# A change to a kernel

A Trainium2 kernel in Tile. Each change is traced through the code before it is run; then its result is given, and at the end why.

## The inputs

From the reference program:

~~~python
D_MODEL = 1024
BATCH = 1
SEQ = 128
DEPTH = 2
DEC_BATCH = 1
DEC_SEQ = 512
PAST_LEN = 128
GRID_W = 64
N_DIRS = 2
D_A = D_MODEL // 4
RW_HEAD = 64
H_A = D_A // RW_HEAD
LORA_W = 64
LORA_A = 64
LORA_G = 128
D_B = D_MODEL // 2
DIFF_DH = 64
H_B = D_B // (2 * DIFF_DH)
D_C = D_MODEL // 4
HY_ORDER = 2
HY_DIRS = 2
HY_BANDS = 16
HY_EMB = 1 + 2 * HY_BANDS
HY_FFN = 64
HY_TARGET = 1e-2
HY_SHORT_PCT = 0.3
HY_LONG_PCT = 1.5
D_FF = 4 * D_MODEL
ROPE_BASE = 10000.0
Q_BLOCK = 128
RMS_EPS = 1e-6
GN_EPS = 64e-5
COL_SIZES = (3 * D_A, 2 * LORA_W, 2 * LORA_A, LORA_G, D_B, D_B, D_B, 3 * D_C)
IN_COLS = sum(COL_SIZES)
kernel_name = 'hybrid_rwkv7_diffattn_hyena_dit_step'
_first_inputs = setup_inputs
_narrow_inputs = setup_inputs
~~~

The reference program's inputs, by name, type and shape:

~~~text
x_prompt: float32 [1, 128, 1024]
x_sample: float32 [1, 512, 1024]
state_rwkv: float32 [1, 2, 2, 4, 64, 64]
cache_k: float32 [1, 2, 128, 4, 2, 64]
cache_v: float32 [1, 2, 128, 4, 128]
c: float32 [1, 1024]
c_ctx: float32 [1024]
w_mod: float32 [2, 1024, 6144]
b_mod: float32 [2, 6144]
g_mix_pre: float32 [2, 1024]
g_mix_post: float32 [2, 1024]
g_ffn_pre: float32 [2, 1024]
g_ffn_post: float32 [2, 1024]
w_in: float32 [2, 1024, 3456]
rwkv_conv: float32 [2, 3, 768]
rwkv_w0: float32 [2, 2, 256]
rwkv_w2: float32 [2, 2, 64, 256]
rwkv_a0: float32 [2, 2, 256]
rwkv_a2: float32 [2, 2, 64, 256]
rwkv_g2: float32 [2, 128, 256]
rwkv_kk: float32 [2, 256]
rwkv_ka: float32 [2, 256]
rwkv_rk: float32 [2, 4, 64]
rwkv_ln_w: float32 [2, 256]
rwkv_ln_b: float32 [2, 256]
diff_lq1: float32 [2, 64]
diff_lk1: float32 [2, 64]
diff_lq2: float32 [2, 64]
diff_lk2: float32 [2, 64]
diff_subln: float32 [2, 128]
hy_conv_w: float32 [2, 3, 768]
hy_conv_b: float32 [2, 768]
hy_w1: float32 [2, 33, 64]
hy_b1: float32 [2, 64]
hy_freq: float32 [2, 64]
hy_w2: float32 [2, 64, 64]
hy_b2: float32 [2, 64]
hy_w3: float32 [2, 64, 1024]
hy_decay: float32 [2, 256]
hy_bias: float32 [2, 2, 256]
w_out: float32 [2, 1024, 1024]
w_ff1: float32 [2, 1024, 4096]
w_ff2: float32 [2, 4096, 1024]
~~~

## The kernel

This version passes the check below. Parts that the changes do not touch are left out, as marked.

~~~python
import math
from contextlib import ExitStack
import numpy as np
import concourse.bass as bass
import concourse.tile as tile
from concourse import mybir
F32 = mybir.dt.float32
F32R = mybir.dt.float32r
F16 = mybir.dt.float16
AF = mybir.ActivationFunctionType
ALU = mybir.AluOpType
AX = mybir.AxisListType
PSUM = bass.MemoryType.PSUM
P = 128
NL = 2
TL = 512
TC = 128
T = TL + TC
NT = T // P
D = 1024
KD = D // P
CW = math.exp(-0.5)
MAGIC = 1.5 * 2.0 ** 23
TWO_PI_HI = 6.28125
TWO_PI_LO = 2.0 * math.pi - 6.28125
V_GMP, V_GFP, V_RCONV, V_W0, V_A0, V_KK, V_KA, V_RK, V_LNW, V_LNB = 0, 8, 16, 34, 38, 42, 44, 46, 48, 50
V_HCONV, V_HCB, V_HBIAS, V_SUBLN, V_B1, V_FREQ, V_B2 = 52, 70, 76, 80, 81, 82, 83
NV = 84
def _round12(x):
    m, e = np.frexp(np.asarray(x, np.float64))
    return np.ldexp(np.rint(m * 4096.0) / 4096.0, e)
def _hl(c):
    h = _round12(c)
    return h.astype(np.float32), _round12(c - h).astype(np.float32)
def _consts():
# ... lines 36 to 50 left out
    hs = (f[:, None] // 64 == np.arange(2)[None]).astype(f32)
# ... lines 52 to 64 left out
    cs = np.stack([np.tile(np.cos(ang), (2, 1)), np.tile(np.sin(ang) * sgn, (2, 1))], 1)
# ... lines 66 to 87 left out
    def pack(ms):
        out = []
        for m in ms:
            h, l = _hl(m)
            for q in (h, l):
                out.append(q.reshape(-1, P, q.shape[1]).transpose(1, 0, 2).reshape(P, -1))
        return np.ascontiguousarray(np.stack(out, 1).reshape(P, -1))
# ... lines 95 to 99 left out
class Net:
    def __init__(self, ctx, tc, I, O, dbg=None, nl=NL):
        self.ctx, self.tc, self.nc, self.I, self.O = ctx, tc, tc.nc, I, O
        self.dbg = dbg or {}
        self.nl = nl
        self.n = 0
        self.rr = 0
    def psum(self, c, **kw):
        for nm, n in kw.items():
            self.n += 1
            setattr(self, nm, c.enter_context(self.tc.tile_pool(name=f"{nm}_{self.n}", bufs=n, space=PSUM,
                                                                reuse_waits="tile")))
    def sb(self, c, name, bufs, side=None):
        self.n += 1
        kw = {} if side is None else {"side": side}
        return c.enter_context(self.tc.tile_pool(name=f"{name}_{self.n}", bufs=bufs, reuse_waits="tile", **kw))
    def t(self, pool, shape, dt=F32, tag=None, nm=None, bufs=None):
        self.n += 1
        nm = nm or tag
        kw = {} if bufs is None else {"bufs": bufs}
        return pool.tile(shape, dt, name=f"{nm}_{self.n}", tag=tag, **kw)
    def split(self, h, l, src, he="v", le="v"):
        self.copy(he, h, src)
        eng = {"v": self.nc.vector, "g": self.nc.gpsimd}[le]
        eng.tensor_tensor(out=l, in0=src, in1=h.bitcast(F32), op=ALU.subtract)
    def copy(self, e, out, in_):
        if e == "a":
            self.nc.scalar.copy(out, in_)
        elif e == "v":
            self.nc.vector.tensor_copy(out, in_)
        else:
            self.nc.gpsimd.tensor_copy(out, in_)
    def pairA(self, dt, nm):
        x = self.t(self.pA, [P, 2, T], dt, "A", nm)
        return x[:, 0], x[:, 1]
    def pb2(self, nm="b2"):
        return self.t(self.b2, [P, 2, 512], F32, "b2", nm)
    def phz(self, nm="hz"):
        return self.t(self.hz, [P, 2, 512], F32, "hz", nm)
    def pb1(self, nm="b1"):
        return self.t(self.b1, [P, 512], F32, "b1", nm)
    def pc1(self, nm="c1"):
        return self.t(self.c1, [P, 512], F32, "c1", nm)
    def mm3(self, out, a, b, first, last):
        nc = self.nc
        nc.tensor.matmul(out, a[0], b[0], start=first, stop=False)
        nc.tensor.matmul(out, a[0], b[1], start=False, stop=False)
        nc.tensor.matmul(out, a[1], b[0], start=False, stop=last)
    def load_w(self, src, pool=None):
        nc = self.nc
        r = self.t(self.pwr, [P, 1024], F32, "wr")
        nc.sync.dma_start(r, src)
        if pool is None:
            h = self.t(self.pwh, [P, 1024], F32R, "wh")
            l = self.t(self.pwl, [P, 1024], F32R, "wl")
        else:
            h, l = (self.t(pool, [P, 1024], F32R, tg, bufs=4) for tg in ("sh", "sl"))
        self.rr += 1
        self.split(h, l, r, he="a" if self.rr % 2 else "v", le="g" if self.rr % 3 == 0 else "v")
        return h, l
    def col(self, i, n=1, p0=0, p1=P):
        return self.vec[p0:p1, i:i + n]
    def setup(self):
        nc, tc, ctx, I = self.nc, self.tc, self.ctx, self.I
        ep = lambda *a, **k: ctx.enter_context(tc.tile_pool(*a, **k))
# ... lines 165 to 167 left out
        self.pA = ep(name="A", bufs=8)
# ... lines 169 to 171 left out
        def cload(name, shape, dt=F32):
            x = self.t(pc, shape, dt, name)
            (nc.sync if dt == F32 else nc.gpsimd).dma_start(x, I["k_" + name])
            return x
# ... lines 176 to 197 left out
        nc, I = self.nc, self.I
# ... lines 199 to 225 left out
        nc, I = self.nc, self.I
        ps = self.t(self.pm, [P, 512], F32, self.pmtag, "psmod")
# ... lines 228 to 248 left out
    def mt(self, pool, nm):
        return self.t(pool, [P, T], F32, "S", nm)[:, :512]
    def mod_cols(self, rows, js):
        ps = self.t(self.pm, [P, 512], F32, self.pmtag, "pscol")
        for a, j in enumerate(js):
            for q in range(4):
                o = (a * 4 + q) * 2
                self.nc.tensor.matmul(ps[:, o:o + 2], rows[:, q * P:(q + 1) * P], self.i2[:, j], start=True, stop=True)
        return ps[:, :16].rearrange("p (k c) -> p k c", c=2)
    def mod_scale(self, ps, gi, nm, vec):
        g = self.t(self.pl, [P, KD, 2], F32, nm)
        self.nc.vector.scalar_tensor_tensor(out=g, in0=ps, scalar=1.0,
                                            in1=vec[:, gi:gi + 8].unsqueeze(2).to_broadcast([P, KD, 2]),
                                            op0=ALU.add, op1=ALU.mult)
        return g
    def mod_shift(self, ps, nm):
        s = self.t(self.pl, [P, KD, 2], F32, nm)
        self.nc.vector.tensor_copy(s, ps)
        return s
    def mod_rows(self, rows, js):
        d = self.t(self.pd, [2, 1024], F32, f"grow{self.n}")
        for a, j in enumerate(js):
            self.nc.sync.dma_start(d[:, a * 512:a * 512 + 512], rows[32 * j:32 * j + 2])
        return d
    def mod_gate(self, d, pool):
        out = []
        for c in range(2):
            g = self.t(pool, [P, 1024], F32, f"gate{c}", bufs=1)
            self.nc.sync.dma_start(g, d[c:c + 1].partition_broadcast(P))
            out.append(g.rearrange("p (a b) -> p a b", a=2))
        return out
    def mods(self, l, pool):
        rs = []
        yield from self.mod_group(l, 0, pool, rs)
        self.S1 = self.mod_shift(self.mod_cols(rs[0], (0, 1)), "S1")
        self.G1 = self.mod_scale(self.mod_cols(rs[0], (2, 3)), V_GMP, "G1", self.vecs[l])
        yield
    def mods_late(self, l, pool, out):
        rs = []
        yield from self.mod_group(l, 1, pool, rs)
        d1 = self.mod_rows(rs[0], (0, 1))
        S2 = self.mod_shift(self.mod_cols(rs[0], (2, 3)), "S2")
        yield
        yield from self.mod_group(l, 2, pool, rs)
        G2 = self.mod_scale(self.mod_cols(rs[1], (0, 1)), V_GFP, "G2", self.vecs[l])
        d2 = self.mod_rows(rs[1], (2, 3))
        out += [d1, S2, G2, d2]
        yield
        if l + 1 < self.nl:
            yield from self.mods(l + 1, pool)
    def rstd(self, pool, ss, n, eps, shape, nm="rstd"):
        r = self.t(pool, shape, F32, nm + "m")
        self.nc.gpsimd.tensor_scalar(out=r, in0=ss, scalar1=1.0 / n, scalar2=eps, op0=ALU.mult, op1=ALU.add)
        o = self.t(pool, shape, F32, nm)
        self.nc.gpsimd.tensor_tensor(out=o, in0=r, in1=self.mhalf[:shape[0]].to_broadcast(shape), op=ALU.pow)
        return o
    def denseA(self, src, act, apart=False):
        h, l = self.load_w(src)
        ps = self.pb2("psA")
        def mm(k, i, a, b, hf):
            self.nc.tensor.matmul(ps[:, hf, :320], (h, l)[a][:, k * P:(k + 1) * P],
                                  act[b][k][:, hf * 320:hf * 320 + 320],
                                  start=k == 0 and i == 0, stop=k == KD - 1 and i == 2)
# ... lines 312 to 323 left out
    def denseB(self, pss, srcs, act, order=None):
        n = len(srcs)
        order = order or range(n)
        for q, i in enumerate(order):
            w = self.load_w(srcs[i])
            for j in range(NT):
                self.pairs(pss[j], w, act, i, j, q == 0, q == n - 1)
    def pairs(self, ps, w, act, i, j, first, last):
        for kk in range(2):
            k = 2 * i + kk
            a = (act[0][k][:, j * P:(j + 1) * P], act[1][k][:, j * P:(j + 1) * P])
            b = (w[0][:, kk * 512:kk * 512 + 512], w[1][:, kk * 512:kk * 512 + 512])
            self.mm3(ps, a, b, first and kk == 0, last and kk == 1)
    def five(self):
        x, y = self.pb2("psB"), self.pb2("psB")
        return [x[:, 0], x[:, 1], y[:, 0], y[:, 1], self.pc1("psB1")]
    def dense_apart(self, srcs, act, pool):
        ws = [self.load_w(s, pool) for s in srcs]
        n = len(srcs)
        for j in range(NT):
            ps = self.pb1("psD") if j % 2 else self.pc1("psD")
            for i in range(n):
                self.pairs(ps, ws[i], act, i, j, i == 0, i == n - 1)
            yield j, ps
    def conv(self, u, w0, step, out, bias=None):
        nc = self.nc
        wm, wc, wp = (self.col(w0 + j * step) for j in range(3))
        if bias is None:
            nc.scalar.activation(out, u, AF.Copy, scale=wc)
        else:
            nc.scalar.activation(out, u, AF.Identity, scale=wc, bias=bias)
        for a, b in ((0, TL), (TL, T)):
            nc.vector.scalar_tensor_tensor(out=out[:, a + 1:b], in0=u[:, a:b - 1], scalar=wm, in1=out[:, a + 1:b],
                                           op0=ALU.mult, op1=ALU.add)
            nc.vector.scalar_tensor_tensor(out=out[:, a:b - 1], in0=u[:, a + 1:b], scalar=wp, in1=out[:, a:b - 1],
                                           op0=ALU.mult, op1=ALU.add)
    def h2(self, x):
        return x.rearrange("p (h n) -> p h n", h=2)
    def mm640(self, lhsT, rhs, parts=P):
        ps = self.phz("ps640")
        pairs = lhsT if isinstance(lhsT, list) else [(lhsT, rhs)]
        for hf in range(2):
            for i, (a, b) in enumerate(pairs):
                self.nc.tensor.matmul(ps[:parts, hf, :320], a, b[:, hf * 320:hf * 320 + 320],
                                      start=i == 0, stop=i == len(pairs) - 1)
        return ps[:parts, :, :320]
    def headscale(self, pool, sq, n, eps, fn):
        nc = self.nc
        ps = self.pb1("pshs")
        for j in range(NT):
            nc.tensor.matmul(ps[:, 2 * j:2 * j + 2], sq[:, j * P:(j + 1) * P], self.hsum, start=True, stop=True)
        m = self.t(pool, [P, 2 * NT], F32, "hsm")
        nc.vector.tensor_scalar(out=m, in0=ps[:, :2 * NT], scalar1=1.0 / n, scalar2=eps, op0=ALU.mult, op1=ALU.add)
        r = self.t(pool, [P, 2 * NT], F32, "hsr")
        nc.gpsimd.tensor_tensor(out=r, in0=m, in1=self.mhalf.to_broadcast([P, 2 * NT]), op=ALU.pow)
        rb = sq
        nc.vector.tensor_copy(rb.rearrange("p (j f) -> p j f", f=64), r.unsqueeze(2).to_broadcast([P, 2 * NT, 64]))
        yield
        for a, b in ((0, 384), (384, T)):
            ps = self.pb1("pshb")
            for j in range(a, b, P):
                nc.tensor.matmul(ps[:, j - a:j - a + P], rb[:, j:j + P], self.ident, start=True, stop=True)
            fn(slice(a, b), ps[:, :b - a])
            yield
    def attention(self, l, pool, fill):
        rope = self.t(self.pA, [P, 2, T], F32, "A", "rope")[:, :, :TL]
        self.nc.sync.dma_start(rope, self.I["k_rope"].rearrange("p (a b) -> p a b", a=2))
        heads, units = {}, []
        heads[0] = self.at_head(l, 0, rope, pool)
        stages = (self.at_scores, self.at_values, self.at_out)
        todo = [(h, j) for h in range(4) for j in range(NT)]
        for n in range(len(todo) + 2):
            if n < len(todo):
                h, j = todo[n]
                if j == 2 and h < 3:
                    heads[h + 1] = self.at_head(l, h + 1, rope, pool)
                units.append({"j": j, "h": h, "head": heads[h]})
            for k, f in enumerate(stages):
                if 0 <= n - k < len(todo):
                    f(units[n - k], pool)
            if n >= 16:
                next(fill, None)
    def at_head(self, l, h, rope, pool):
        nc, I = self.nc, self.I
        rot = [(i + 16) % 32 for i in range(32)]
        hs = slice(h * P, (h + 1) * P)
        kk = self.t(self.pA, [P, 2, T], F32, "A", "kk")
        uk, kr = kk[:, 0], kk[:, 1]
        uq = self.t(pool, [P, T], F32, "ql", bufs=1)
        nc.sync.dma_start(uk, self.Qd[4 + h])
        nc.sync.dma_start(uq, self.Qd[h])
        nc.sync.dma_start(kr[:, TL:], I["cache_kT"][l, h])
        vt = self.t(pool, [P, NT + 1, P], F32, "vt")
        nc.sync.dma_start(vt[:, :NT], self.Vd[:, :, hs])
        nc.sync.dma_start(vt[:, NT], I["cache_v"][l][:, hs])
        qp = self.t(self.pA, [P, 2, T], F32, "A", "qp")
        nc.gpsimd.memset(qp[64:, 0], 0.0)
        nc.gpsimd.memset(qp[:64, 1], 0.0)
        for src, isq in ((uk, 0), (uq, 1)):
            sh = self.t(pool, [P, TL], F32, "rsh", bufs=1)
            nc.vector.stream_shuffle(sh, src[:, :TL], rot)
            s2 = sh
            nc.gpsimd.tensor_tensor(out=s2, in0=sh, in1=rope[:, 1], op=ALU.mult)
            cs = self.t(pool, [P, TL], F32, "rcs", bufs=1)
            nc.vector.tensor_tensor(out=cs, in0=src[:, :TL], in1=rope[:, 0], op=ALU.mult)
            if isq:
                for m in range(2):
                    r = slice(64 * m, 64 * m + 64)
                    nc.vector.tensor_tensor(out=qp[r, m, :TL], in0=cs[r], in1=s2[r], op=ALU.add)
                    nc.scalar.copy(qp[r, m, TL:], src[r, TL:])
            else:
                nc.vector.tensor_tensor(out=kr[:, :TL], in0=cs, in1=s2, op=ALU.add)
        yb = self.t(pool, [P, T], F32, "yb", bufs=1)
        return {"uk": uk, "kr": kr, "qp": qp, "vt": vt, "yb": yb}
    def at_scores(self, u, pool):
        nc, H, j = self.nc, u["head"], u["j"]
        lat = j < 4
        nk = u["nk"] = T if lat else TC
        pm = []
        s = self.t(pool, [P, 2], F32, "asum")
        for m in range(2):
            q = H["qp"][:, m, j * P:(j + 1) * P]
            ps = self.t(self.pss, [P, 1024], F32, "pss")
            if lat:
                nc.tensor.matmul(ps[:, :TL], q, H["kr"][:, :TL], start=True, stop=True)
                nc.tensor.matmul(ps[:, TL:T], q, H["kr"][:, TL:], start=True, stop=True)
            else:
                nc.tensor.matmul(ps[:, :TC], q, H["uk"][:, TL:], start=True, stop=True)
            mn = self.t(pool, [P, 1], F32, "amin")
            nc.vector.tensor_reduce(out=mn, in_=ps[:, :nk], axis=AX.X, op=ALU.min)
            pe = self.t((self.pwh, self.pwl)[m], [P, 1024], F32, ("wh", "wl")[m], "pexp")[:, :T]
            nc.scalar.activation(pe[:, :nk], ps[:, :nk], AF.Exp, bias=mn, scale=-1.0, accum_out=s[:, m:m + 1])
            pm.append(pe)
        rc = self.t(pool, [P, 1], F32, "arec")
        nc.vector.reciprocal(rc, s[:, 1:2])
        cf = self.t(pool, [P, 1], F32, "acf")
        nc.vector.scalar_tensor_tensor(out=cf, in0=s[:, 0:1], scalar=rc, in1=self.nlam, op0=ALU.mult, op1=ALU.mult)
        e0 = u["e0"] = self.t(pool, [P, 1], F32, "ae0", bufs=4)
        nc.gpsimd.tensor_tensor(out=e0, in0=s[:, 0:1], in1=s[:, 0:1], op=ALU.mult)
        w = u["w"] = pm[0]
        nc.vector.scalar_tensor_tensor(out=w[:, :nk], in0=pm[1][:, :nk], scalar=cf, in1=w[:, :nk],
                                       op0=ALU.mult, op1=ALU.add)
    def at_values(self, u, pool):
        nc, w, nk, j = self.nc, u["w"], u["nk"], u["j"]
        wt = self.t(self.pwr, [P, 1024], F32, "wr", "awt")[:, :T]
        for i0 in range(0, nk, TL):
            w_ = min(TL, nk - i0)
            pst = self.pb1("pst")
            for i in range(w_ // P):
                nc.tensor.transpose(pst[:, i * P:(i + 1) * P], w[:, i0 + i * P:i0 + (i + 1) * P], self.ident)
            self.copy("a" if i0 or j % 2 else "v", wt[:, i0:i0 + w_], pst[:, :w_])
        pso = self.t(self.pso, [P, 512], F32, "pso")[:, :P]
        for i in range(nk // P):
            v = u["head"]["vt"][:, (i if i < 4 else NT) if j < 4 else 4]
            nc.tensor.matmul(pso, wt[:, i * P:(i + 1) * P], v, start=i == 0, stop=i == nk // P - 1)
        o = u["o"] = self.t(pool, [P, P], F32, "ao")
        nc.scalar.copy(o, pso)
    def at_out(self, u, pool):
        nc, o, j, yb = self.nc, u["o"], u["j"], u["head"]["yb"]
        on = self.t(pool, [P, P], F32, "aon")
        ss = self.t(pool, [P, 1], F32, "ass")
        nc.scalar.activation(on, o, AF.Square, accum_out=ss)
# ... lines 486 to 491 left out
        nc.tensor.transpose(psy, on, self.ident)
        nc.scalar.activation(yb[:, j * P:(j + 1) * P], psy, AF.Copy, scale=self.slw)
        if j == NT - 1:
            nc.sync.dma_start(self.Yd[2 + u["h"]], yb)
    def emit_mix(self, pool, tmp, mix, k):
        y = self.t(tmp, [P, T], F32, "ym")
        self.nc.sync.dma_start(y, self.Yd[k])
        x = self.t(pool, [P, 2, T], F32R, "M", bufs=8)
        self.split(x[:, 0], x[:, 1], y, "a", "g" if k % 3 == 2 else "v")
        mix[0][k], mix[1][k] = x[:, 0], x[:, 1]
        if "mix" in self.dbg:
            self.nc.sync.dma_start(self.dbg["mix"][k], y)
    @staticmethod
    def weave(*gens, back=None):
        gens = list(gens)
        while gens:
            for g in list(gens):
                try:
                    next(g)
                except StopIteration:
                    gens.remove(g)
            if back is not None:
                next(back, None)
    @staticmethod
    def mesh(*gens):
        gens = list(gens)
        while gens:
            for g in list(gens):
                try:
                    next(g)
                    yield
                except StopIteration:
                    gens.remove(g)
    @staticmethod
    def chain(*gens):
        for g in gens:
            yield from g
    def rw_operands(self, l, ur, pool, tmp):
        nc, I = self.nc, self.I
        pk, prw = pool
        ptmp, psm = tmp
        w2, a2 = (self.t(psm, [P, 256], F32, nm, bufs=1) for nm in ("w2", "a2"))
        g2 = self.t(prw, [P, 256], F32, "g2", bufs=1)
        for x, nm in ((w2, "w2"), (a2, "a2"), (g2, "g2")):
            nc.sync.dma_start(x, I[nm][l])
        smask = self.t(psm, [P, 2, NT, P], F16, "smask", bufs=1)
        nc.gpsimd.memset(smask, 1.0)
        nc.gpsimd.memset(smask[:, 0, :, 0:1], 0.0)
        nc.gpsimd.memset(smask[:, 1, :, P - 1:P], 0.0)
        self.npair = 0
        uw, ua, ug0 = ur[6:9]
        ug = self.t(pk, [P, T], F32, "ug", bufs=1)
        nc.scalar.activation(uw, uw, AF.Tanh)
        nc.scalar.activation(ug, ug0, AF.Tanh, scale=0.5)
        nc.vector.tensor_scalar(out=ug, in0=ug, scalar1=0.5, scalar2=0.5, op0=ALU.mult, op1=ALU.add)
        S = lambda nm: self.t(ptmp, [P, T], F32, "S", nm)
        self.rw = [{"ug": ug, "g2": g2} for _ in range(2)]
        def pair(nm):
            self.npair += 1
            if self.npair > 10:
                return self.t(self.pA, [P, 2, T], F32, "A", nm)
            return self.t(self.pA2, [P, 2, T], F32, "A2", nm)
        def start(p):
            w = self.rw[p]
            r, k, v = (ur[2 * i + p] for i in range(3))
            s = S("ksq")
            nc.scalar.activation(s, k, AF.Square, scale=self.col(V_KK + p))
            kk = S("kk")
            vt = self.t(pk, [P, T], F32, "vt")
            w.update(r=r, k=k, v=v, kk=kk, kds=self.t(pk, [P, T], F32, "bon"),
                     vt=vt.rearrange("p (j t) -> p j t", j=NT), s=[None] * 2, done=set())
            yield from self.headscale(psm, s, 0.25, 4e-12, lambda sl, bc: nc.vector.scalar_tensor_tensor(
                out=kk[:, sl], in0=k[:, sl], scalar=self.col(V_KK + p), in1=bc, op0=ALU.mult, op1=ALU.mult))
            yield from self.tokmajor(vt, v)
        def prep(p):
            return [self.rw_prep(l, p, d, self.rw[p], uw, ua, w2, a2, smask, S, pair, prw, psm) for d in range(2)]
        def tail(p):
            w = self.rw[p]
            for d in range(2):
                tok = pair("tok")
                w["s"][d]["tok"] = tok.rearrange("p q (j t) -> p q j t", j=NT)
                for q in range(2):
                    yield from self.tokmajor(tok[:, q], w["s"][d]["BK"][:, q].rearrange("p j t -> p (j t)"))
            kds = w["bon"] = w["kds"]
            nc.vector.scalar_tensor_tensor(out=kds, in0=w["r"], scalar=self.col(V_RK + p), in1=kds,
                                           op0=ALU.mult, op1=ALU.mult)
            yield from self.each640([(self.bones, kds)], lambda sl, ps: nc.vector.tensor_tensor(
                out=kds[:, sl], in0=w["v"][:, sl], in1=ps, op=ALU.mult))
        yield from self.mesh(start(0), start(1))
        yield from self.mesh(*prep(0))
        yield from self.mesh(tail(0), *prep(1))
        yield from tail(1)
    def rw_begin(self, pool, pG):
        nc = self.nc
        self.bp = [self.t(pool, [P, 2, 2, P], F32, f"bp{i}", bufs=1) for i in range(2)]
        for x in self.bp:
            nc.gpsimd.memset(x, 0.0)
        self.nbp = self.ng = 0
        def groups(p):
            ss = self.rw[p]["s"]
            g = [{"ent": [(ss[d], j) for j in ss[d]["order"][a:a + 2]]} for a in (0, 2) for d in range(2)]
            return g + [{"ent": [(ss[0], 4), (ss[1], 4)]}]
        self.gs = [groups(0), groups(1)]
        self.inv = [self.rw_inverse(G, pG, pool, i) for i, G in enumerate(self.gs[0] + self.gs[1])]
        for g in self.inv[:2]:
            for _ in range(2):
                next(g)
                yield
    def rw_scan(self, l, pool, pG, fin, back):
        nc = self.nc
        def one_dir(p, Gs, d):
            for G, idx in ((Gs[d], (0, 1)), (Gs[2 + d], (0, 1)), (Gs[4], (d,))):
                while "tf" not in G:
                    yield
                yield from self.rw_states(l, p, G, idx, w_[p]["vt"], w_[p]["y5"], w_[p]["done"], pool)
            ready[p] += 1
        def finish_when(p):
            while ready[p] < 2:
                yield
            yield from finish(p)
        def inv_at(g, tick):
            for _ in range(tick):
                yield
            yield from g
        def finish(p):
            w = self.rw[p]
            yacc, bon = w["yacc"], w["bon"]
            yc = self.t(fin, [P, T], F32, "yc", bufs=1)
            yield from self.each640([(self.bones, yacc)], lambda sl, ps: nc.vector.scalar_tensor_tensor(
                out=yc[:, sl], in0=ps, scalar=-1.0 / 64, in1=yacc[:, sl], op0=ALU.mult, op1=ALU.add))
            s = yacc
            nc.scalar.activation(s, yc, AF.Square)
            yield from self.headscale(pool, s, 64.0, 64e-5, lambda sl, bc: nc.vector.scalar_tensor_tensor(
                out=yc[:, sl], in0=yc[:, sl], scalar=self.col(V_LNW + p), in1=bc, op0=ALU.mult, op1=ALU.mult))
            nc.vector.scalar_tensor_tensor(out=yc, in0=yc, scalar=self.col(V_LNB + p), in1=bon,
                                           op0=ALU.add, op1=ALU.add)
            yield from self.each640([(w["g2"][:, p * P:(p + 1) * P], w["ug"])], lambda sl, ps: nc.vector.tensor_tensor(
                out=yc[:, sl], in0=yc[:, sl], in1=ps, op=ALU.mult))
            nc.sync.dma_start(self.Yd[p], yc)
        w_, ready = self.rw, [0, 0]
        for p in range(2):
            w_[p]["yacc"] = self.t(fin, [P, T], F32, "yacc")
            w_[p]["y5"] = w_[p]["yacc"].rearrange("p (j t) -> p j t", j=NT)
        gs = self.gs
        actors = [one_dir(p, gs[p], d) for p in range(2) for d in range(2)]
        actors += [inv_at(g, max(4 * i - 2, 0)) for i, g in enumerate(self.inv)]
        self.weave(*actors, finish_when(0), finish_when(1), back=back)
        for _ in back:
            pass
    def each640(self, pairs, fn):
        for hf in range(2):
            sl = slice(hf * 320, hf * 320 + 320)
            ps = self.pb1("ps640")[:, :320]
            for i, (a, b) in enumerate(pairs):
                self.nc.tensor.matmul(ps, a, b[:, sl], start=i == 0, stop=i == len(pairs) - 1)
            fn(sl, ps)
            yield
    def rw_prep(self, l, p, d, w, tw, ua, w2, a2, smask, S, pair, pool, psm):
        nc, I = self.nc, self.I
        r, k, kk, kds = w["r"], w["k"], w["kk"], w["kds"]
        fs = slice(p * P, (p + 1) * P)
        v5 = lambda x: x.rearrange("p (j t) -> p j t", j=NT)
        ds_ = slice(64 * d, 64 * d + 64)
        sw, aa = S("sw"), S("aa")
        nc.scalar.activation(self.h2(sw), self.mm640(w2[ds_, fs], tw[ds_]), AF.Tanh, scale=0.5,
                             bias=self.hb[:, 2 * d + p:2 * d + p + 1])
        yield
        nc.vector.tensor_scalar(out=sw, in0=sw, scalar1=0.5, scalar2=0.5, op0=ALU.mult, op1=ALU.add)
        nc.scalar.activation(self.h2(aa), self.mm640(a2[ds_, fs], ua[ds_]), AF.Tanh, scale=0.5,
                             bias=self.hb[:, 4 + 2 * d + p:5 + 2 * d + p])
        yield
        L = S("L")
        sm = smask[:, d].rearrange("p j t -> p (j t)")
        rev = slice(None) if d == 0 else slice(None, None, -1)
        nc.vector.tensor_tensor_scan(out=L[:, rev], data0=sm[:, rev], data1=sw[:, rev], initial=0.0,
                                     op0=ALU.mult, op1=ALU.add)
        mid, end = (63, 127) if d == 0 else (64, 0)
        yield
        pmid = self.t(pool, [P, NT], F32, "pmid", bufs=4)
        nc.scalar.activation(pmid, v5(L)[:, :, mid], AF.Exp, scale=-CW)
        lm = self.t(psm, [P, NT], F32, "lmid")
        nc.vector.tensor_copy(lm, v5(L)[:, :, mid])
        Lc = L
# ... lines 675 to 677 left out
        ZR = pair("ZR")
        Z, R = ZR[:, 0], ZR[:, 1]
        nc.scalar.activation(R, Lc, AF.Exp, scale=-CW)
        pend = self.t(pool, [P, NT], F32, "pend", bufs=4)
        nc.vector.tensor_copy(pend, v5(R)[:, :, end])
        nc.scalar.activation(Z, sw, AF.Exp, scale=-CW)
        pi = L
        nc.scalar.activation(pi, Lc, AF.Exp, scale=CW)
        nc.vector.scalar_tensor_tensor(out=Z, in0=Z, scalar=-2.0, in1=kk, op0=ALU.mult, op1=ALU.mult)
        nc.gpsimd.tensor_tensor(out=R, in0=R, in1=r, op=ALU.mult)
        yield
        BK = pair("BK")
        nc.vector.scalar_tensor_tensor(out=BK[:, 0], in0=aa, scalar=1.0, in1=kk, op0=ALU.add, op1=ALU.mult)
        nc.vector.tensor_tensor(out=BK[:, 0], in0=BK[:, 0], in1=pi, op=ALU.mult)
        nc.vector.tensor_scalar(out=aa, in0=aa, scalar1=self.hka[:, p:p + 1], scalar2=self.omka[:, p:p + 1],
# ... lines 693 to 703 left out
        s0 = self.t(psm, [P, 64], F32, "s0")
# ... lines 705 to 710 left out
        w["s"][d] = {"d": d, "order": order, "ZR": q4(ZR), "Z": v5(Z), "R": v5(R), "BK": q4(BK), "st": st, "cur": 0,
                "pmid": pmid, "pend": pend}
    def tokmajor(self, out, src):
        for a, b in ((0, 384), (384, T)):
            ps = self.pb1("pstr")
            for j in range(a, b, P):
                self.nc.tensor.transpose(ps[:, j - a:j - a + P], src[:, j:j + P], self.ident)
            self.nc.scalar.copy(out[:, a:b], ps[:, :b - a])
            yield
    def bank4(self, pool, tag):
        return self.t(pool, [P, 512], F32, tag).rearrange("p (u t) -> p u t", u=4)
    def rw_inverse(self, G, pG, pool, ci):
# ... lines 723 to 726 left out
        us = range(4)
# ... lines 728 to 749 left out
        H = lambda nm, bufs, dt=F16: self.t(pG, [P, 4, P], dt, nm, bufs=bufs)
# ... lines 751 to 759 left out
        ps = self.bank4(self.px, "px")
# ... lines 761 to 784 left out
        ps = self.bank4(self.px, "px")
# ... lines 786 to 789 left out
        ps = self.bank4(self.px, "px")
# ... lines 791 to 795 left out
    def rw_states(self, l, p, G, idx, vt, yacc, done, pool):
        nc, O = self.nc, self.O
        gb, gk, tf = G["gb"], G["gk"], G["tf"]
        for i in idx:
# ... lines 800 to 810 left out
            X = self.t(pool, [P, P], F32, "sX")
# ... lines 812 to 816 left out
            SA = self.t(pool, [P, P], F32, "sA")
# ... lines 818 to 854 left out
    def sinp(self, pool, out, x, shape):
        nc = self.nc
        q = self.t(pool, shape, F32, "hs", "hq")
        nc.vector.tensor_scalar(out=q, in0=x, scalar1=1.0 / (2.0 * math.pi), scalar2=MAGIC, op0=ALU.mult, op1=ALU.add)
        nc.vector.tensor_scalar(out=q, in0=q, scalar1=-MAGIC, scalar2=None, op0=ALU.add)
        nc.vector.scalar_tensor_tensor(out=x, in0=q, scalar=-TWO_PI_HI, in1=x, op0=ALU.mult, op1=ALU.add)
        nc.vector.scalar_tensor_tensor(out=x, in0=q, scalar=-TWO_PI_LO, in1=x, op0=ALU.mult, op1=ALU.add)
        nc.vector.tensor_scalar(out=x, in0=x, scalar1=3.14159250, scalar2=-3.14159250, op0=ALU.min, op1=ALU.max)
        nc.scalar.activation(out, x, AF.Sin)
    def hyena_filters(self, l, tp):
        nc, I = self.nc, self.I
# ... lines 866 to 954 left out
        nc.gpsimd.tensor_scalar(out=nrm[:, 4:], in0=nrm[:, 4:], scalar1=1.0 / 128, scalar2=None, op0=ALU.mult)
    def cload(self, pool, shape, src, tag, bufs):
        x = self.t(pool, shape, F32R, tag, bufs=bufs)
        self.nc.gpsimd.dma_start(x, src)
        return x
    def hyena_consts(self, pool):
        f = [self.cload(pool, [P, 1024], self.I["k_dftf"][:, i * 1024:(i + 1) * 1024], f"dftf{i}", 1) for i in range(4)]
        f = [x.rearrange("p (q k c) -> p q k c", q=2, k=2) for x in f]
        self.dftf = {(par, cs): f[2 * par + cs] for par in range(2) for cs in range(2)}
        c = self.cload(pool, [P, 1024], self.I["k_dftc"], "dftc", 1)
        self.dftc = c.rearrange("p (s q c) -> p s q c", s=4, q=2)
    def dft_piece(self, pool, src, par, cs):
        i = par * 2 + cs
        x = self.cload(pool, [P, 1024], self.I[src][:, i * 1024:(i + 1) * 1024], "dft", 4)
        return x.rearrange("p (q k c) -> p q k c", q=2, k=2)
    def long_conv(self, l, o, z, gate, pool, last=False):
        nc = self.nc
        nrm = self.nrm[l]
        H = lambda dt, nm: self.t(pool, [P, 512], dt, "H", nm, bufs=13)
        c2 = lambda x: x.rearrange("p (a c) -> p a c", c=256)
        F = []
        for cs in range(2):
# ... lines 977 to 995 left out
        Z = []
        for cs in range(2):
# ... lines 998 to 1013 left out
        ps = self.pb1("psz")
        for cs in range(2):
# ... lines 1016 to 1018 left out
        def cmul(zr, zi, fr, fi, w):
            t1, t2, t3 = (c2(H(F32, "cm"))[:, :w] for _ in range(3))
            nc.vector.tensor_tensor(out=t1, in0=zr, in1=fr, op=ALU.mult)
            nc.gpsimd.tensor_tensor(out=t2, in0=zi, in1=fi, op=ALU.mult)
            nc.vector.tensor_tensor(out=t1, in0=t1, in1=t2, op=ALU.subtract)
            nc.vector.tensor_tensor(out=t3, in0=zr, in1=fi, op=ALU.mult)
            nc.gpsimd.tensor_tensor(out=zi, in0=zi, in1=fr, op=ALU.mult)
            nc.vector.tensor_tensor(out=t3, in0=t3, in1=zi, op=ALU.add)
            return t1, t3
# ... lines 1028 to 1071 left out
    def hyena(self, l, x, pool):
        c = self.cload(pool, [P, 1024], self.I["k_dftc"], "dftc", 1)
        self.dftc = c.rearrange("p (s q c) -> p s q c", s=4, q=2)
        z1 = self.long_conv(l, 0, x[4:6], x[0:2], pool)
        z2 = self.long_conv(l, 1, z1, x[2:4], pool, True)
        for ct in range(2):
            self.nc.sync.dma_start(self.Yd[6 + ct], z2[ct])
# ... lines 1079 to 1092 left out
    def norm_tok(self, x, out, pool):
        nc = self.nc
        ss = self.t(pool, [P, 1], F32, "ss")
        nc.scalar.activation(out, x, AF.Square, accum_out=ss)
        r = self.rstd(pool, ss, D, 1e-6, [P, 1])
        nc.vector.tensor_scalar(out=out, in0=x, scalar1=r, scalar2=None, op0=ALU.mult)
    def act_tiles(self):
        x = [self.t(self.pA, [P, 2, T], F32R, "A", f"act{k}") for k in range(KD)]
        return [y[:, 0] for y in x], [y[:, 1] for y in x]
    def norm_feat(self, xn, j0, j1, G, S, act, pool):
# ... lines 1103 to 1105 left out
        for k in range(KD):
# ... lines 1107 to 1111 left out
            m = min(b, TL) - a
            nc.scalar.activation(y[:, :m], ps[:, :m], AF.Identity, scale=G[:, k, 0:1], bias=S[:, k, 0:1])
            if b > TL:
                nc.vector.tensor_scalar(out=y[:, m:w], in0=ps[:, m:w], scalar1=G[:, k, 1:2], scalar2=S[:, k, 1:2],
                                        op0=ALU.mult, op1=ALU.add)
            self.split(act[0][k][:, a:b], act[1][k][:, a:b], y[:, :w], "a" if k % 2 else "v", "g" if k % 4 == 0 else "v")
    def prologue(self, xsrc):
        nc = self.nc
        with ExitStack() as c:
            self.psum(c, b2=2, hz=1)
            ph = self.sb(c, "hf", 2, "right")
            pn = self.sb(c, "n", 2)
            px = self.sb(c, "nx", 5)
            self.pm, self.pmtag = self.b2, "b2"
            self.small(0)
# ... lines 1127 to 1131 left out
            for _ in mods:
                pass
            act = self.act_tiles()
            xn = []
            for j in range(NT):
# ... lines 1137 to 1139 left out
                self.norm_tok(x, y, pn)
                xn.append(y)
                if j == 2:
                    self.norm_feat(xn, 0, 3, self.G1, self.S1, act, pn)
# ... lines 1144 to 1147 left out
        return act
    def column(self, l, i, act, out, apart=False, scale=1.0):
        ps = self.denseA(self.I["w_in"][l, i], act, apart)
        self.nc.scalar.activation(self.h2(out), ps, AF.Copy, scale=scale)
        if "u" in self.dbg:
            self.nc.sync.dma_start(self.dbg["u"][i], out)
    def hyena_rwkv_columns(self, l, act, pR, ph):
        hx = []
        for i in range(6):
            u = self.t(ph, [P, T], F32, "uhr", bufs=2)
            self.column(l, 17 + i, act, u, i < 2)
            x = self.t(ph, [P, T], F32, f"hx{i}")
            self.conv(u, V_HCONV + i, 6, x, bias=self.col(V_HCB + i))
            hx.append(x)
        self.hyena(l, hx, ph)
        ur = [None] * 9
        for i in (6, 7, 8, 0, 2, 4, 1, 3, 5):
            x = self.t(pR, [P, T], F32, "S", f"u{i}")
            if i < 6:
                u = self.t(ph, [P, T], F32, "uhr", bufs=2)
                self.column(l, 8 + i, act, u)
                self.conv(u, V_RCONV + i, 6, x)
            else:
                self.column(l, 8 + i, act, x)
            ur[i] = x
        return ur
    def qkv_columns(self, l, act, pool):
        nc, I, O = self.nc, self.I, self.O
        for i in range(8):
            u = self.t(pool, [P, T], F32, "us")
            self.column(l, i, act, u, scale=-0.125 if i < 4 else 1.0)
            nc.sync.dma_start(self.Qd[i], u)
            if i >= 4:
                nc.sync.dma_start(O["ck"][l, i - 4], u[:, TL:])
        x, y = self.pb2("psB"), self.pb2("psB")
        pss = [x[:, 0], x[:, 1], y[:, 0], y[:, 1], self.phz("psB1")[:, 0]]
        self.denseB(pss, [I["w_v"][l, i] for i in range(4)], act)
        for j in range(NT):
            v = self.t(pool, [P, 512], F32, "vs")
            self.copy("v" if j % 2 else "a", v, pss[j])
            nc.sync.dma_start(self.Vd[:, j], v)
            if j == 4:
                nc.sync.dma_start(O["cv"][l], v)
    def layer(self, l, act, xsrc, xdst):
        nc, tc, I, O = self.nc, self.tc, self.I, self.O
        self.vec = self.vecs[l]
        last = l == self.nl - 1
        self.nlam, self.slw, self.omka, self.hb, self.hka = self.sm[l]
        dram = lambda nm, shape: self.t(self.pd, shape, F32, f"{nm}{l}")
        self.Yd = [dram(f"mix{i}_", [P, T]) for i in range(KD)]
        self.Qd = [dram(f"qk{i}_", [P, T]) for i in range(8)]
        x1d = dram("x1_", [NT, P, D])
        self.Vd = dram("v_", [P, NT, 512])
        late = []
        cR, c = ExitStack(), ExitStack()
        pR = self.sb(cR, "ur", 9, "right")
        with ExitStack() as c1:
            self.psum(c1, b2=2, hz=1)
            with ExitStack() as ch:
                ur = self.hyena_rwkv_columns(l, act, pR, self.sb(ch, "hy", 1))
            prw = self.sb(c, "rw", 2)
            pk = self.sb(c, "rk", 2)
            self.pA2 = self.sb(c, "ra", 10)
            ptmp, psm = self.sb(cR, "rt", 9, "right"), self.sb(cR, "rv", 2, "right")
            with ExitStack() as cq:
                pq = self.sb(cq, "qkv", 2)
                for _ in self.rw_operands(l, ur, (pk, prw), (ptmp, psm)):
                    pass
                self.qkv_columns(l, act, pq)
        cR.close()
        with ExitStack() as ca:
            self.psum(ca, pss=2, pst=1, pso=1)
            prs, prg = self.sb(c, "rs", 2, "right"), self.sb(c, "rg", 2, "right")
            self.attention(l, self.sb(ca, "at", 2), self.rw_begin(prs, prg))
        with c:
            self.psum(c, px=3, pq=2, pm=1)
            self.pmtag = "pm"
            pfin = self.sb(c, "rf", 2)
            pM = self.sb(c, "rm", 2)
            self.rw_scan(l, prs, prg, pfin, self.mods_late(l, pM, late))
        d1, S2, G2, d2 = late
        with ExitStack() as c0:
            self.psum(c0, b2=2, c1=2)
            pacc = self.sb(c0, "acc", 1)
            acc = [self.t(pacc, [P, D], F32, f"acc{j}") for j in range(NT)]
            with ExitStack() as c:
                pM = self.sb(c, "M", 1)
                px = self.sb(c, "x", 3)
                pm = self.sb(c, "nm", 2)
                pw = self.sb(c, "w4", 4)
                gate = self.mod_gate(d1, px)
                mix = [[None] * KD, [None] * KD]
                for k in (2, 3, 4, 5, 6, 7, 0, 1):
                    self.emit_mix(pM, pm, mix, k)
                pss = self.five()
                self.denseB(pss, [I["w_out"][l, 0, i] for i in range(4)], mix, (1, 2, 3, 0))
                for j in range(NT):
                    self.copy("a", acc[j][:, :512], pss[j])
                act = self.act_tiles()
                for j, ps in self.dense_apart([I["w_out"][l, 1, i] for i in range(4)], mix, pw):
# ... lines 1248 to 1256 left out
                self.norm_feat(acc, 3, 5, G2, S2, act, pm)
            px = self.sb(c0, "x", 2)
            pm = self.sb(c0, "nm", 2)
            gate = self.mod_gate(d2, px)
            pf = self.sb(c0, "f", 17)
            pw = self.sb(c0, "w4", 4)
            for ch in range(4):
                fh, fl = [], []
                for i in range(8):
# ... lines 1266 to 1271 left out
                    self.split(h, lo, r, "a", "v")
                    fh.append(h)
                    fl.append(lo)
                for hf in range(2):
                    src = [I["w_ff2"][l, ch, hf, i] for i in range(4)]
                    hs = slice(hf * 512, hf * 512 + 512)
                    if ch < 3 or hf == 0:
                        pss = self.five()
                        self.denseB(pss, src, (fh, fl))
                        for j in range(NT):
                            if ch == 0:
                                self.copy("a", acc[j][:, hs], pss[j])
                            else:
                                nc.vector.tensor_tensor(out=acc[j][:, hs], in0=pss[j], in1=acc[j][:, hs], op=ALU.add)
            if not last:
                act = self.act_tiles()
            for j, ps in self.dense_apart(src, (fh, fl), pw):
                x = self.t(px, [P, D], F32, "x")
                nc.sync.dma_start(x, x1d[j])
# ... lines 1291 to 1301 left out
    def run(self):
        self.setup()
        x0 = self.I["x"]
        xs = [x0] + [self.t(self.pd, [NT, P, D], F32, f"x2_{l}") for l in range(self.nl - 1)] + [self.O["y"]]
        self.Fd = [self.t(self.pd, [2, 2, P, 1280], F32, f"spec{l}") for l in range(self.nl)]
        act = self.prologue(x0)
        for l in range(self.nl):
            act = self.layer(l, act, xs[l], xs[l + 1])
_COLS_A = list(range(1152, 2176)) + list(range(0, 1152)) + list(range(2688, 3456))
def _arrays(inp):
    A = np.ascontiguousarray
# ... lines 1313 to 1328 left out
    def cols(x):
        return x.reshape(NL, -1, P).transpose(0, 2, 1)
    def pad(x):
        return np.concatenate([x, np.zeros_like(x)], 1)[:, :, None]
# ... lines 1333 to 1352 left out
_OUTS = {"y": (NT, P, D), "stT": (NL, 2, 2, P, 64), "ck": (NL, 4, P, P), "cv": (NL, P, 512)}
def _results(o):
    y = o["y"].reshape(T, D)
    st = o["stT"].reshape(NL, 2, 4, 64, 64).transpose(0, 1, 2, 4, 3)[None]
    ck = o["ck"].reshape(NL, 4, 2, 64, P).transpose(0, 4, 1, 2, 3)[None]
    cv = o["cv"].reshape(NL, P, 4, P)[None]
    A = np.ascontiguousarray
    return A(y[None, TL:]), A(y[None, :TL]), A(st), A(ck), A(cv)
def kernel(**inputs):
    import concourse.bacc as bacc
    from concourse.bass_utils import run_bass_kernel_spmd
    arrays = _arrays(inputs)
    nc = bacc.Bacc("TRN2", target_bir_lowering=False, num_devices=1)
    I = {k: nc.dram_tensor(f"in_{k}_dram", v.shape, mybir.dt.from_np(v.dtype), kind="ExternalInput").ap()
         for k, v in arrays.items()}
    O = {k: nc.dram_tensor(f"out_{k}_dram", s, F32, kind="ExternalOutput").ap() for k, s in _OUTS.items()}
    with tile.TileContext(nc, schedule_with_timeline_sim=True) as tc, ExitStack() as ctx:
        Net(ctx, tc, I, O).run()
    r = run_bass_kernel_spmd(nc, [{f"in_{k}_dram": v for k, v in arrays.items()}], core_ids=[0])
    return _results({k: r.results[0][f"out_{k}_dram"] for k in _OUTS})
~~~

## The check

Each version is built for the chip and then run in the instruction-level simulator with its race detector on. The run must end, and the outputs must be finite and agree with the reference within bounds. A version can fail by a data race, a semaphore race, a deadlock, NaN or inf, wrong values, a read of memory that it has not written, or a refusal by the build. The simulator fills memory that was never written with NaN and refuses most reads of bytes that still belong to an earlier tile. Tile gives a tile its slot at its first write; tiles of one tag take their slots in the order in which the code first writes them, while other ready work may be reordered; a deadlock over slots is found when the kernel is built.

## Change 1, to the kernel above

~~~diff
--- before.py
+++ after.py
@@ -385,56 +385,61 @@
                 nc.tensor.matmul(ps[:, j - a:j - a + P], rb[:, j:j + P], self.ident, start=True, stop=True)
             fn(slice(a, b), ps[:, :b - a])
             yield
-    def attention(self, l, pool, fill):
-        rope = self.t(self.pA, [P, 2, T], F32, "A", "rope")[:, :, :TL]
-        self.nc.sync.dma_start(rope, self.I["k_rope"].rearrange("p (a b) -> p a b", a=2))
-        heads, units = {}, []
-        heads[0] = self.at_head(l, 0, rope, pool)
+    def attention(self, l, pool, head, fill):
+        units = []
         stages = (self.at_scores, self.at_values, self.at_out)
         todo = [(h, j) for h in range(4) for j in range(NT)]
+        nxt = head
         for n in range(len(todo) + 2):
             if n < len(todo):
                 h, j = todo[n]
+                if j == 0:
+                    head = nxt
+                    self.at_v(l, h, head)
+                    head["yb"] = self.t(pool, [P, T], F32, "yb", bufs=1)
                 if j == 2 and h < 3:
-                    heads[h + 1] = self.at_head(l, h + 1, rope, pool)
-                units.append({"j": j, "h": h, "head": heads[h]})
+                    nxt = self.at_head(l, h + 1)
+                units.append({"j": j, "h": h, "head": head})
             for k, f in enumerate(stages):
                 if 0 <= n - k < len(todo):
                     f(units[n - k], pool)
             if n >= 16:
                 next(fill, None)
-    def at_head(self, l, h, rope, pool):
+        for _ in fill:
+            pass
+    def at_tile(self, nm):
+        return self.t(self.pA, [P, 2, T], F32, "A", nm)
+    def at_head(self, l, h):
         nc, I = self.nc, self.I
         rot = [(i + 16) % 32 for i in range(32)]
-        hs = slice(h * P, (h + 1) * P)
-        kk = self.t(self.pA, [P, 2, T], F32, "A", "kk")
-        uk, kr = kk[:, 0], kk[:, 1]
-        uq = self.t(pool, [P, T], F32, "ql", bufs=1)
-        nc.sync.dma_start(uk, self.Qd[4 + h])
-        nc.sync.dma_start(uq, self.Qd[h])
-        nc.sync.dma_start(kr[:, TL:], I["cache_kT"][l, h])
-        vt = self.t(pool, [P, NT + 1, P], F32, "vt")
-        nc.sync.dma_start(vt[:, :NT], self.Vd[:, :, hs])
-        nc.sync.dma_start(vt[:, NT], I["cache_v"][l][:, hs])
-        qp = self.t(self.pA, [P, 2, T], F32, "A", "qp")
+        kr = self.at_tile("kr").rearrange("p a t -> p (a t)")
+        nc.sync.dma_start(kr[:, TL:T], I["cache_kT"][l, h])
+        nc.sync.dma_start(kr[:, T:T + TC], self.Qd[4 + h][:, TL:])
+        qp = self.at_tile("qp")
         nc.gpsimd.memset(qp[64:, 0], 0.0)
         nc.gpsimd.memset(qp[:64, 1], 0.0)
-        for src, isq in ((uk, 0), (uq, 1)):
-            sh = self.t(pool, [P, TL], F32, "rsh", bufs=1)
-            nc.vector.stream_shuffle(sh, src[:, :TL], rot)
-            s2 = sh
-            nc.gpsimd.tensor_tensor(out=s2, in0=sh, in1=rope[:, 1], op=ALU.mult)
-            cs = self.t(pool, [P, TL], F32, "rcs", bufs=1)
-            nc.vector.tensor_tensor(out=cs, in0=src[:, :TL], in1=rope[:, 0], op=ALU.mult)
+        for m in range(2):
+            r = slice(64 * m, 64 * m + 64)
+            nc.sync.dma_start(qp[r, m, TL:], self.Qd[h][r, TL:])
+        for isq in range(2):
+            u, sh = (self.t(self.pS, [P, T], F32, "S", nm)[:, :TL] for nm in ("ql", "rsh"))
+            nc.sync.dma_start(u, self.Qd[h if isq else 4 + h][:, :TL])
+            nc.vector.stream_shuffle(sh, u, rot)
+            nc.gpsimd.tensor_tensor(out=sh, in0=sh, in1=self.rope[:, 1], op=ALU.mult)
+            nc.vector.tensor_tensor(out=u, in0=u, in1=self.rope[:, 0], op=ALU.mult)
             if isq:
                 for m in range(2):
                     r = slice(64 * m, 64 * m + 64)
-                    nc.vector.tensor_tensor(out=qp[r, m, :TL], in0=cs[r], in1=s2[r], op=ALU.add)
-                    nc.scalar.copy(qp[r, m, TL:], src[r, TL:])
+                    nc.vector.tensor_tensor(out=qp[r, m, :TL], in0=u[r], in1=sh[r], op=ALU.add)
             else:
-                nc.vector.tensor_tensor(out=kr[:, :TL], in0=cs, in1=s2, op=ALU.add)
-        yb = self.t(pool, [P, T], F32, "yb", bufs=1)
-        return {"uk": uk, "kr": kr, "qp": qp, "vt": vt, "yb": yb}
+                nc.vector.tensor_tensor(out=kr[:, :TL], in0=u, in1=sh, op=ALU.add)
+        return {"kr": kr, "qp": qp}
+    def at_v(self, l, h, head):
+        vt = self.at_tile("vt").rearrange("p a t -> p (a t)")[:, :(NT + 1) * P].rearrange("p (j t) -> p j t", t=P)
+        hs = slice(h * P, (h + 1) * P)
+        self.nc.sync.dma_start(vt[:, :NT], self.Vd[:, :, hs])
+        self.nc.sync.dma_start(vt[:, NT], self.I["cache_v"][l][:, hs])
+        head["vt"] = vt
     def at_scores(self, u, pool):
         nc, H, j = self.nc, u["head"], u["j"]
         lat = j < 4
@@ -446,9 +451,9 @@
             ps = self.t(self.pss, [P, 1024], F32, "pss")
             if lat:
                 nc.tensor.matmul(ps[:, :TL], q, H["kr"][:, :TL], start=True, stop=True)
-                nc.tensor.matmul(ps[:, TL:T], q, H["kr"][:, TL:], start=True, stop=True)
+                nc.tensor.matmul(ps[:, TL:T], q, H["kr"][:, TL:T], start=True, stop=True)
             else:
-                nc.tensor.matmul(ps[:, :TC], q, H["uk"][:, TL:], start=True, stop=True)
+                nc.tensor.matmul(ps[:, :TC], q, H["kr"][:, T:T + TC], start=True, stop=True)
             mn = self.t(pool, [P, 1], F32, "amin")
             nc.vector.tensor_reduce(out=mn, in_=ps[:, :nk], axis=AX.X, op=ALU.min)
             pe = self.t((self.pwh, self.pwl)[m], [P, 1024], F32, ("wh", "wl")[m], "pexp")[:, :T]
@@ -630,7 +635,7 @@
             nc.sync.dma_start(self.Yd[p], yc)
         w_, ready = self.rw, [0, 0]
         for p in range(2):
-            w_[p]["yacc"] = self.t(fin, [P, T], F32, "yacc")
+            w_[p]["yacc"] = self.t(self.pS, [P, T], F32, "S", "yacc")
             w_[p]["y5"] = w_[p]["yacc"].rearrange("p (j t) -> p j t", j=NT)
         gs = self.gs
         actors = [one_dir(p, gs[p], d) for p in range(2) for d in range(2)]
@@ -1171,23 +1176,28 @@
                 self.column(l, 8 + i, act, x)
             ur[i] = x
         return ur
-    def qkv_columns(self, l, act, pool):
+    def qkv_columns(self, l, act, pv):
         nc, I, O = self.nc, self.I, self.O
-        for i in range(8):
-            u = self.t(pool, [P, T], F32, "us")
-            self.column(l, i, act, u, scale=-0.125 if i < 4 else 1.0)
-            nc.sync.dma_start(self.Qd[i], u)
-            if i >= 4:
-                nc.sync.dma_start(O["ck"][l, i - 4], u[:, TL:])
+        for h in range(4):
+            for i in (4 + h, h):
+                u = self.t(self.pS, [P, T], F32, "S")
+                self.column(l, i, act, u, scale=-0.125 if i < 4 else 1.0)
+                nc.sync.dma_start(self.Qd[i], u)
+                if i >= 4:
+                    nc.sync.dma_start(O["ck"][l, i - 4], u[:, TL:])
+        self.rope = self.t(self.pS, [P, 2, TL], F32, "rope", bufs=1)
+        nc.sync.dma_start(self.rope, I["k_rope"].rearrange("p (a b) -> p a b", a=2))
+        head = self.at_head(l, 0)
         x, y = self.pb2("psB"), self.pb2("psB")
         pss = [x[:, 0], x[:, 1], y[:, 0], y[:, 1], self.phz("psB1")[:, 0]]
         self.denseB(pss, [I["w_v"][l, i] for i in range(4)], act)
         for j in range(NT):
-            v = self.t(pool, [P, 512], F32, "vs")
+            v = self.t(pv, [P, 512], F32, "vs")
             self.copy("v" if j % 2 else "a", v, pss[j])
             nc.sync.dma_start(self.Vd[:, j], v)
             if j == 4:
                 nc.sync.dma_start(O["cv"][l], v)
+        return head
     def layer(self, l, act, xsrc, xdst):
         nc, tc, I, O = self.nc, self.tc, self.I, self.O
         self.vec = self.vecs[l]
@@ -1200,6 +1210,7 @@
         self.Vd = dram("v_", [P, NT, 512])
         late = []
         cR, c = ExitStack(), ExitStack()
+        self.pS = self.sb(c, "q", 4, "right")
         pR = self.sb(cR, "ur", 9, "right")
         with ExitStack() as c1:
             self.psum(c1, b2=2, hz=1)
@@ -1208,23 +1219,20 @@
             prw = self.sb(c, "rw", 2)
             pk = self.sb(c, "rk", 2)
             self.pA2 = self.sb(c, "ra", 10)
-            ptmp, psm = self.sb(cR, "rt", 9, "right"), self.sb(cR, "rv", 2, "right")
-            with ExitStack() as cq:
-                pq = self.sb(cq, "qkv", 2)
-                for _ in self.rw_operands(l, ur, (pk, prw), (ptmp, psm)):
-                    pass
-                self.qkv_columns(l, act, pq)
+            ptmp, psm = self.sb(cR, "rt", 6, "right"), self.sb(cR, "rv", 2, "right")
+            for _ in self.rw_operands(l, ur, (pk, prw), (ptmp, psm)):
+                pass
+            with ExitStack() as cv:
+                head0 = self.qkv_columns(l, act, self.sb(cv, "vs", 2))
         cR.close()
+        prs, prg = self.sb(c, "rs", 2, "right"), self.sb(c, "rg", 2, "right")
         with ExitStack() as ca:
             self.psum(ca, pss=2, pst=1, pso=1)
-            prs, prg = self.sb(c, "rs", 2, "right"), self.sb(c, "rg", 2, "right")
-            self.attention(l, self.sb(ca, "at", 2), self.rw_begin(prs, prg))
+            self.attention(l, self.sb(ca, "at", 2), head0, self.rw_begin(prs, prg))
         with c:
             self.psum(c, px=3, pq=2, pm=1)
             self.pmtag = "pm"
-            pfin = self.sb(c, "rf", 2)
-            pM = self.sb(c, "rm", 2)
-            self.rw_scan(l, prs, prg, pfin, self.mods_late(l, pM, late))
+            self.rw_scan(l, prs, prg, self.sb(c, "rf", 1), self.mods_late(l, self.pS, late))
         d1, S2, G2, d2 = late
         with ExitStack() as c0:
             self.psum(c0, b2=2, c1=2)
~~~

### Trace

1. Hunks in order.
 - `attention`/`at_head`: takes a ready `head`. `vt` moves to tag "A" (`self.pA`, 8 slots), where `kr` and `qp` already were, and `ql`/`rsh` to tag "S" of the new `self.pS`. The rope table becomes `self.rope`. Context K goes to `kr[:, T:T + TC]`. `at_v` is new. The fill generator is drained at the end.
 - `at_scores`: key slices become `kr[:, TL:T]` and `kr[:, T:T + TC]`.
 - `rw_scan`: `yacc` moves from "rf" to `self.pS` tag "S".
 - `qkv_columns`: `u` moves to `self.pS`. Order becomes `(4 + h, h)`. It loads `self.rope`, runs `at_head(l, 0)` before `denseB`, and returns the head.
 - `layer`: `self.pS` (4, right) opens first. "rt" goes from 9 to 6. "qkv" is replaced by "vs", opened after `rw_operands`. `prs`/`prg` open earlier, "rf" drops to 1, "rm" goes, and `mods_late` gets `self.pS`.

2. New `kr` layout. The tile is [P, 2, 640], flattened to 1280 columns. Rotated keys fill 0..512, the cache 512..640 and context K 640..768. The readers use `:TL`, `TL:T` and `T:T + TC`, exactly those three ranges. `vt` takes 6*128 = 768 of 1280 columns, and all six blocks are written by the two DMAs. No unwritten byte is read.

3. `qp`. Memsets write rows 64.. of plane 0 and rows ..64 of plane 1. The DMAs write `qp[r, m, TL:]` and the adds write `qp[r, m, :TL]`. With m=0, r=0..64; with m=1, r=64..128. All of [P, 2, 640] is covered, and values match the earlier `uq` copy.

4. Is `Qd` written before head 0 reads it? The column loop stores all eight `Qd[i]` before `head = self.at_head(l, 0)`. `Vd` is stored in `qkv_columns`, and `at_v` first runs in `attention`. These are pool tiles, so the dependencies are tracked.

5. Tag "A" during `qkv_columns`. `act` holds all 8 slots. `pair` counts 4 (prep 0), 2 (tail 0), 4 (prep 1), 2 (tail 1), so numbers 11 and 12, the `tok` tiles of p=1, come from "A". Next are `kr` and `qp` of head 0. Could `denseB` wait on them? It needs only `act`, weights and PSUM. After its first weight block (i=0), act 0 and 1 are done, which frees two slots for `tok`. After i=1, act 2 and 3 free two more for `kr` and `qp`. No cycle arises here.

6. Tag "A" during attention. Without the fill, two `tok` are held, plus `kr`, `qp`, `vt` of head h and `kr`, `qp` of h+1, making 7; the next `vt` makes 8. That fits.

7. Tag "S" of `self.pS`, 4 slots. The column tiles `u` release after their stores. One `at_head` uses ql, rsh, ql, rsh, at most four. In the scan, two `yacc` tiles are held, leaving two for `mods_late`, which formerly had a 2-slot pool. `mod_group` is left out, so its own count cannot be checked.

8. Pool nesting. On the right: `pS`, then `pR`, `ptmp`, `psm`, closed by `cR.close()`, then `prs`, `prg`. On the left: "vs" opens above "ra" and closes before "at". Each side closes last-in first-out.

9. "rt" now has 6 slots. Which tiles of its tag "S" are live together? `S = lambda nm: self.t(ptmp, [P, T], F32, "S", nm)` serves `start` and `rw_prep`. By hand:
 - `mesh(start(0), start(1))`: `ksq` and `kk` for p=0 and p=1, 4 slots. `ksq` doubles as `rb` in `headscale` and is released when its matmuls end. `kk` of p=0 is read in prep(0). `kk` of p=1 is read in prep(1). Held after start: 2.
 - `mesh(*prep(0))` alternates d=0 and d=1 at each `yield`. The first writes are sw(d0), sw(d1), aa(d0), aa(d1). Held: 2 + 4 = 6, every slot.
 - Next in code is the scan for d=0, `tensor_tensor_scan(out=L[:, rev], ..., data1=sw[:, rev]`, the first write of `L`. It needs a seventh slot.

10. Can any of the six be released before that scan?
 - sw(d0) and sw(d1): each is read by its own scan, which writes `L`, and again by `nc.scalar.activation(Z, sw, AF.Exp, scale=-CW)`. sw(d0) cannot go before L(d0) exists. sw(d1) needs L(d1), later still in the tag order.
 - kk of p=1: its readers are `Z` and `BK[:, 0]` of prep(1), whose own sw and aa come later in the same tag.
 - kk of p=0: its readers are `in1=kk` into `Z` and into `BK[:, 0]`.
 - aa: its first printed reader writes `BK[:, 0]`, which does not itself read `L`.

11. Could that `aa` reader run early and free a slot? `BK` and `ZR` both come from `self.pA2` under tag "A2" (pairs 1 to 4). Code order writes `ZR` of d=0 first, and its first printed write is `nc.scalar.activation(R, Lc, AF.Exp, scale=-CW)` with `Lc = L`. Same-tag first writes keep code order, so `BK` cannot get its slot before `ZR`, and `ZR` needs `L`. The `Z` write from `sw` would not help, since the scan also has to read `sw`. Lines 675 to 677 and 693 to 703 are left out. They follow the scan in the code, and whatever they read, the printed readers of `sw`, `kk` and `aa` already hold all six slots.

12. Could reordering put L(d0) ahead of aa(d1)? Both carry tag "S" of one pool, and aa(d1) is written first in the code: each `mesh` turn gives d1 its aa step before d0 reaches the scan. The order is fixed. The old size of 9 covered the peak of 2 + 2 + 2 + 2 = 8, and 6 does not. The scan waits for a release that waits on the scan.

13. Weighing. Data ranges, `Qd`/`Vd` ordering, tag "A" and pool nesting hold up. The "rt" cut gives a cycle independent of timing, in layer 0, ahead of all the new attention code: eight tiles must live together in six slots. The space total cannot be formed from the printed lines, though this change shrinks "rt" by 3*2560 bytes per partition. The forecast is a slot deadlock found when the kernel is built.

Verdict before the run: it deadlocks (chance of passing: 5 in 100).

### Result

The version deadlocked.

~~~text
DeadlockException: Deadlock detected!
Tile s0_738_3081 (needed by I-3082, InstDMACopy from kernel.py::710) is waiting for a slot of tag 's0' of pool 'rv_653' (bufs=2); all of that tag's slots are held by s0_703_2964, s0_706_2972.
Tile L_689_2915 (needed by I-2916, InstTensorScalarPtr from kernel.py::671) is waiting for a slot of tag 'S' of pool 'rt_652' (bufs=6); all of that tag's slots are held by aa_682_2894, aa_685_2900, kk_660_2827, kk_667_2843, sw_681_2893, sw_684_2899.
Tile ps640_714_2990 (needed by I-2991, InstMatmult from kernel.py::367) is waiting for a slot of tag 'hz' of pool 'hz_439' (bufs=1); all of that tag's slots are held by ps640_711_2984.
Tile wh_815_3722 (needed by I-3724, InstTensorCopy from kernel.py::129) is waiting for a slot of tag 'wh' of pool 'wh' (bufs=2); all of that tag's slots are held by wh_809_3650, wh_812_3686.
Tile ql_860_3906 (needed by I-3908, InstDMACopy from kernel.py::426) is waiting for a slot of tag 'S' of pool 'q_436' (bufs=4); all of that tag's slots are held by ql_801_3630, ql_803_3637, rsh_802_3631, rsh_804_3638.
If the tiles on a line above must be live at the same time, raise bufs= for their tag or give some of them another tag.
  line 1377, in kernel: with tile.TileContext(nc, schedule_with_timeline_sim=True) as tc, ExitStack() as ctx:
~~~

## Trying a fix

Steps 9 to 12 found it: `L_689` waits on tag 'S' of 'rt_652' (bufs=6), held by `kk_660`, `kk_667`, two `sw` and two `aa`. The two long-lived `kk` tiles need other slots; the four of `self.pS`, idle until `qkv_columns`, supply them without enlarging a pool.

~~~diff
--- before.py
+++ after.py
@@ -562,5 +562,5 @@
             s = S("ksq")
             nc.scalar.activation(s, k, AF.Square, scale=self.col(V_KK + p))
-            kk = S("kk")
+            kk = self.t(self.pS, [P, T], F32, "S", "kk")
             vt = self.t(pk, [P, T], F32, "vt")
             w.update(r=r, k=k, v=v, kk=kk, kds=self.t(pk, [P, T], F32, "bon"),
~~~

Without `kk`, the peak in "rt" is two each of `sw`, `aa` and `L`, exactly six. The `kk` tiles take two of four slots in `self.pS`; their readers in `prep(1)` depend on no later `u` tile, so the columns can follow. No pool grows. The remaining risks are a left-out "S" tile in `rw_prep`, the slot count of `mod_group` beside two `yacc`, and a later fault that the deadlock hid. Chance of passing: 77 in 100.

The patched version passed the check.

The pass confirms that `rt_652` at six slots serves the prep once the two `kk` tiles lie in `self.pS`; it was not run on a chip. "The two long-lived `kk` tiles need other slots" is too strong: by the printed readers, one more slot in "rt" would also break the cycle. Lines 675 to 677 and 693 to 703, which could hold further readers, are left out. The patch cures the fault.

## Why change 1 failed

The rule, from the statement of the check, is that a tile gets its slot at its first write, in code order within a tag. A tile whose remaining readers depend on a later tile of its own tag, directly or through the slot order of another tag, cannot make room for that tile or for any that the tag writes before it. Before change 1, nine slots kept the interleaved writes of the prep clear of this.

On a chip. The build stops while the instructions are being ordered, so no program exists and nothing reaches a chip.

The trace in hindsight. Steps 9 to 11 decided it. Step 13 has a false statement, and one count is higher than the need (step 12).

Step 12: "The old size of 9 covered the peak of 2 + 2 + 2 + 2 = 8". Eight is the overlap in code order. By the printed readers, 7 slots are required, since `sw` of d=0 can end at its `Z` write before `L` of d=1 starts.

Step 13: "eight tiles must live together in six slots". By the same count, seven must.

Step 7 left the use of `mod_group` open. The patched version keeps `self.pS` at 4 and passed, which settles that doubt for that run.

To carry over. When a change lowers `bufs` of a tag, list its first writes in code order, interleaved where generators share the tag. At each one, count the new tile and the earlier tiles whose remaining readers depend on it or on a later tile of the tag, directly or through the slot order of another tag. The required count can be below the number of all tiles that overlap in code order.
